# A change to a kernel

A Trainium2 kernel in raw Bass. Each change is traced through the code before it is run; then its result is given, and at the end why.

## The inputs

From the reference program:

~~~python
D_MODEL = 1024
BATCH = 1
SEQ = 256
DEPTH = 2
NORM_EPS = 1e-6
CONV_WIDTH = 4
DN_HEADS = 4
DN_HEAD_DIM = 128
DN_WIDTH = DN_HEADS * DN_HEAD_DIM
DN_CHUNK = 64
MB_HEADS = 4
MB_HEAD_DIM = 128
MB_WIDTH = MB_HEADS * MB_HEAD_DIM
MB_BLOCK = 256
MB_TOP_K = 3
MB_QUERY_BLOCK = 16
MB_SCALE = MB_HEAD_DIM ** -0.5
ROPE_THETA = 500000.0
ROPE_DIMS = MB_HEAD_DIM // 4
LRU_WIDTH = 512
LRU_GROUPS = 8
LRU_GROUP_DIM = LRU_WIDTH // LRU_GROUPS
LRU_C = 8.0
N_BRANCH = 3
FFN_HIDDEN = -(-8 * D_MODEL // (3 * 256)) * 256
IN_SPLIT_WIDTHS = (DN_WIDTH, DN_WIDTH, DN_WIDTH, DN_WIDTH, DN_HEADS, DN_HEADS,
                   MB_WIDTH, MB_WIDTH, MB_WIDTH, LRU_WIDTH, LRU_WIDTH, N_BRANCH * D_MODEL)
IN_COLS = sum(IN_SPLIT_WIDTHS)
kernel_name = 'hybrid_deltanet_moba_rglru_block'
~~~

The reference program's inputs, by name, type and shape:

~~~text
x: float32 [1, 256, 1024]
norm_mix: float32 [2, 1024]
w_in: float32 [2, 1024, 7688]
b_gate: float32 [2, 3072]
dn_conv: float32 [2, 4, 1536]
dn_a_log: float32 [2, 4]
dn_dt_bias: float32 [2, 4]
dn_norm: float32 [2, 128]
dn_out: float32 [2, 512, 1024]
mb_out: float32 [2, 512, 1024]
lru_conv_w: float32 [2, 4, 512]
lru_conv_b: float32 [2, 512]
lru_w_r: float32 [2, 8, 64, 64]
lru_b_r: float32 [2, 512]
lru_w_i: float32 [2, 8, 64, 64]
lru_b_i: float32 [2, 512]
lru_lambda: float32 [2, 512]
lru_out: float32 [2, 512, 1024]
w_o: float32 [2, 1024, 1024]
norm_ffn: float32 [2, 1024]
ffn_in: float32 [2, 1024, 5632]
ffn_down: float32 [2, 2816, 1024]
norm_final: float32 [1024]
~~~

## The kernel

This version passes the check below. Parts that the changes do not touch are left out, as marked.

~~~python
from contextlib import ExitStack
import numpy as np
import concourse.bass as bass
from concourse import mybir
F32 = mybir.dt.float32
F32R = mybir.dt.float32r
I32 = mybir.dt.int32
ALU = mybir.AluOpType
ACT = mybir.ActivationFunctionType
AX = mybir.AxisListType.X
P = 128
D = 1024
T = 256
L = 2
HEADS = 4
HD = 128
CHUNK = 64
NCH = T // CHUNK
TAPS = 4
EPS = 1e-6
FFN = 2816
KT = D // P
HALF = 1024
C_IN = 30
C_Y = 6
C_WO = 4
PAIRS = FFN // 256
C_FFN = 3 * PAIRS
CH = C_IN + C_Y + C_WO + C_FFN
NH = 2 * CH
FFN0 = C_IN + C_Y + C_WO
RING = 5
AHEAD = RING - 1
TQ, TK, TV, TMQ, TMK, TMV, TLX, TLY, TZ, TG = 0, 4, 8, 12, 16, 20, 24, 28, 32, 36
NT = 60
OFF = {}
def _place(names):
    at = 0
    for name, n in names:
        OFF[name] = at
        at += n
    return at
NPAR = _place([("wab", KT * 8), ("conv", 16 * TAPS), ("convb", 4), ("br", 4), ("bi", 4), ("lam", 4),
               ("dnorm", 1), ("bg", 24), ("alog", 4), ("dtb", 4), ("wr", 512), ("wi", 512)])
CON = {}
# ... lines 46 to 51 left out
NCON = _at
class Signal:
    def __init__(self, sem, name, known):
        self.sem, self.name = sem, name
        self.base, self.per, self.marks = known.get(name, (0, 0, {}))
        self.n, self.new, self.start = 0, {}, 0
        self.layer = None
    def up(self, step=None):
        self.n += 1
        if step is not None:
            self.new[step] = self.n
        return self.sem, 1
    def open_layer(self):
        self.start, self.n = self.n, 0
        self.pre, self.new = self.new, {}
    def at(self, l, step, prev=False):
        n = self.base + self.marks.get(step, 1)
        if prev:
            return self.sem, l * self.per + (n - self.per)
        return self.sem, l * self.per + n
    def last(self, l, back=0):
        return self.sem, (l * self.per + self.base if l is not None else 0) + self.n - back
    def learnt(self):
        return (self.start, self.n, self.new)
def build(nc, wstream, params, consts, norms, x_in, out, known):
    ctx = ExitStack()
    with ctx:
        def sb(name, shape, dt=F32):
            return ctx.enter_context(nc.sbuf_tensor(name, shape, dt))
        def sem(name):
            return ctx.enter_context(nc.semaphore(name))
# ... lines 83 to 87 left out
        alo = sb("alo", [P, KT, T], F32R)
        proj = sb("proj", [P, NT, T])
        bhi = sb("bhi", [P, 12, T], F32R)
        blo = sb("blo", [P, 12, T], F32R)
# ... lines 92 to 94 left out
        rstd = sb("rstd", [P, T])
        tmp = sb("tmp", [P, 2, 2 * T])
        tmq = sb("tmq", [P, 2 * T])
        Tm = sb("Tm", [P, 8, CHUNK])
        Rm = sb("Rm", [P, 8, CHUNK])
        attnT = sb("attnT", [P, 8, CHUNK])
        Vb = sb("Vb", [P, 8, HD])
        Kend = sb("Kend", [P, 8, HD])
        small = sb("small", [P, 300])
        wabh = sb("wabh", [P, KT * 8], F32R)
        wabl = sb("wabl", [P, KT * 8], F32R)
        bank = [ctx.enter_context(nc.psum_tensor(f"bank{i}", [P, 512], F32)) for i in range(8)]
        loaded_raw = [sem(f"loaded_raw{i}") for i in range(RING)]
        loaded_con, loaded_nrm, loaded_x, loaded_par = (sem(n) for n in ("loaded_con", "loaded_nrm", "loaded_x", "loaded_par"))
        loaded_last = sem("loaded_last")
        stored = sem("stored")
        PE = Signal(sem("tensor_done"), "pe", known)
        DV = Signal(sem("vector_done"), "dv", known)
        AC = Signal(sem("scalar_done"), "ac", known)
        signals = (PE, DV, AC)
        block = ctx.enter_context(nc.Block())
        def c_(name, n=None, p=slice(0, P)):
            return con[p, CON[name]:CON[name] + n]
        def p_(name, i=0, n=1, p=slice(0, P)):
            return par[p, OFF[name] + i:OFF[name] + i + n]
        sm = {}
        at = 0
# ... lines 122 to 128 left out
        def tiles(t, n, p=slice(0, P)):
            return proj[p, t:t + n, :]
        def flat(ap):
            return ap.rearrange("p a b -> p (a b)")
        def mat(t):
            return flat(tiles(t, 2)).rearrange("p (g c) -> p g c", g=8)
        def over(ap, n):
            return ap.unsqueeze(1).broadcast_to([ap.shape[0], n, ap.shape[1]])
        def each(ap, n):
            return ap.unsqueeze(2).broadcast_to([ap.shape[0], ap.shape[1], n])
        SQ, EG, E1, E2, LM, LT = 48, 44, 36, 38, 40, 42
        CM, XM = 8, 10
        PR, PT, VTOK = 48, 54, 44
        S0, WB, VN = 8, 16, 18
        XC, TR, TI, A0, UU, HS = 12, 52, 48, 24, 20, 52
        MIX = 0
        lower, upper = slice(0, 64), slice(64, 128)
        halves = ((0, lower), (1, upper))
        def Sst(i):
            return flat(tiles(S0 + 2 * i, 2)).rearrange("p (h e) -> p h e", h=HEADS)
        Wb = flat(tiles(WB, 2)).rearrange("p (h e) -> p h e", h=HEADS)
        vnb = flat(tiles(VN, 2)).rearrange("p (h e) -> p h e", h=HEADS)
        def b3(i, g):
            return bank[i][:, :].rearrange("p (g c) -> p g c", g=g)
        def ffn_of(c):
            i = c - FFN0
            if i < 2:
                return ("gate", "up")[i], 0
            if i == C_FFN - 1:
                return "down", PAIRS - 1
            j, r = divmod(i - 2, 3)
            return (("gate", j + 1), ("up", j + 1), ("down", j))[r]
        CONV_AT = (5, 6, 8, 10, 12, 15)
        uses = (NH - 1) // RING
        assert NH - 1 == uses * RING
        LAST = NH - 1
        XRAW, XSPLIT = 56, 4
        def raw_of(m):
            return flat(tiles(XRAW, 4)) if m == LAST else raw[:, m % RING, :]
        def whi_of(m):
            return flat(bhi[:, XSPLIT:XSPLIT + 4, :]) if m == LAST else whi[:, m % RING, :]
        def wlo_of(m):
            return flat(blo[:, XSPLIT:XSPLIT + 4, :]) if m == LAST else wlo[:, m % RING, :]
        def gate_bank(j):
            return bank[3 if j == 1 else 0]
        def in_bank(c):
            return bank[4 if c == 2 else c % 2]
        def landed(l, m, nxt=False):
            if m == LAST:
                return loaded_last, 16 * (l + 1)
            return loaded_raw[m % RING], 16 * (l * uses + m // RING + 1 + (uses if nxt else 0))
        def last_user(m):
            return LAST - RING + m
        @block.sync
        def _(sp):
            def load(g, m):
                sp.dma_start(raw_of(m), wstream[g, :, (m % 2) * HALF:(m % 2 + 1) * HALF]).then_inc(
                    loaded_last if m == LAST else loaded_raw[m % RING], 16)
            sp.dma_start(x[:, :, :], x_in).then_inc(loaded_x, 16)
            sp.dma_start(nrm[:, :], norms).then_inc(loaded_nrm, 16)
            for m in range(RING):
                load(m // 2, m)
            sp.dma_start(con[:, :], consts).then_inc(loaded_con, 16)
            with sp.Fori(0, L) as l:
                used = [AC.at(l, ("gates", 29), prev=True), DV.at(l, ("mixed", 3), prev=True)]
                used = [(s, sp.snap(v)) for s, v in used]
                for s, v in used:
                    sp.wait_ge(s, v)
                sp.dma_start(par[:, :], params[l]).then_inc(loaded_par, 16)
                for k in range(NH):
                    m = k + RING
                    chunk = sp.snap(l * CH + (m // 2 if m < NH else CH + (m - NH) // 2))
                    if k < AHEAD:
                        sp.wait_ge(*DV.at(l, ("lo_next", k), prev=True))
                    else:
                        sp.wait_ge(*DV.at(l, ("lo", k if m < NH else k - 1)))
                    load(chunk, m if m < NH else m - NH)
            for i in range(2):
                sp.wait_ge(*DV.at(L - 1, ("out", i)))
                sp.dma_start(out[:, 4 * i:4 * i + 4, :], x[:, 4 * i:4 * i + 4, :]).then_inc(stored, 16)
            sp.wait_ge(stored, 32)
            for m in range(RING):
                sp.wait_ge(*landed(L, m))
        @block.tensor
        def _(pe):
            def products(dst, wcol, m, hi, lo, first, last):
                pe.matmul(dst, whi_of(m)[:, wcol], hi, start=first, stop=False, skip_group_check=True)
                pe.matmul(dst, whi_of(m)[:, wcol], lo, start=False, stop=False, skip_group_check=True)
                return pe.matmul(dst, wlo_of(m)[:, wcol], hi, start=False, stop=last, skip_group_check=True)
            def wait_split(l, k):
                if k < AHEAD:
                    pe.wait_ge(*DV.at(l, ("lo_next", k), prev=True))
                else:
                    pe.wait_ge(*DV.at(l, ("lo", k)))
            def cols(j):
                return slice(j * P, (j + 1) * P)
            def by_output(l, k, dst, start_kt, act_wait=None):
                for i in range(4):
                    kt = start_kt + i
                    if act_wait is not None:
                        act_wait(kt)
                    if i == 3:
                        early_waits(l, k)
                    for n in range(2):
                        ins = products(dst[:, n * T:(n + 1) * T], cols(2 * i + n), k,
                                       ahi[:, kt, :], alo[:, kt, :], kt == 0 and n == 0, kt == KT - 1)
                ins.then_inc(*PE.up(("bulk", k)))
            def y_half(k, base):
                c = k // 2 - C_IN
                br = c % 3
                for i in range(2):
                    kt = (k % 2) * 2 + i
                    for n in range(4):
                        ins = products(bank[base + n // 2][:, (n % 2) * T:(n % 2 + 1) * T], cols(4 * i + n), k,
                                       bhi[:, 4 * br + kt, :], blo[:, 4 * br + kt, :],
                                       kt == 0 and n % 2 == 0, kt == 3)
                ins.then_inc(*PE.up(("bulk", k)))
            def by_contraction(k, hi, lo, first, last):
                for n in range(8):
                    ins = products(bank[4 + n // 2][:, (n % 2) * T:(n % 2 + 1) * T], cols(n), k, hi, lo,
                                   first and n % 2 == 0, last)
                    if last and n % 2:
                        ins.then_inc(*PE.up(("acc", k, n // 2)))
                if not last:
                    ins.then_inc(*PE.up(("bulk", k)))
                else:
                    PE.new[("bulk", k)] = PE.n
            def early_waits(l, k):
                if k == 18:
                    pe.wait_ge(*DV.at(l, "knorm"))
                if k == 20:
                    pe.wait_ge(*DV.at(l, "lmat"))
                if 24 <= k <= 33:
                    i, part = divmod(k - 24, 2)
                    pe.wait_ge(*DV.at(l, ("xcopy", i) if part else ("level", i)))
                if 34 < k <= 45 and (k - 34) % 3 == 1:
                    pe.wait_ge(*DV.at(l, ("w", (k - 34) // 3)))
            def exact(dst, lhsT, rhs, start=True, stop=True):
                return pe.matmul(dst, lhsT, rhs, start=start, stop=stop, skip_group_check=True)
            def norm_sum(l, step):
                pe.wait_ge(*DV.at(l, (step, "acc")))
                for m in range(2):
                    for i in range(2):
                        ins = exact(bank[2][:, m:m + 1], tmq[:, i * T + m * P:i * T + (m + 1) * P], c_("ones", 1), i == 0, i == 1)
                ins.then_inc(*PE.up((step, "sum")))
            def spread(dst, col, m):
                return exact(dst[:, m * P:(m + 1) * P], col.broadcast_to([P, P]), c_("ident", P))
            def norm_spread(l, step):
                pe.wait_ge(*DV.at(l, (step, "nr")))
                for m in range(2):
                    ins = spread(bank[2], sm["nr"][:, m:m + 1], m)
                ins.then_inc(*PE.up((step, "spread")))
            def side(l, k):
                if k == 2:
                    pe.wait_ge(loaded_con, 16)
                    norm_sum(l, "mix")
                    pe.wait_ge(*DV.at(l, "wab"))
                    dst = bank[3][0:8, 0:T]
                    for kt in range(KT):
                        w = slice(kt * 8, kt * 8 + 8)
                        pe.matmul(dst, wabh[:, w], ahi[:, kt, :], start=kt == 0, stop=False, skip_group_check=True)
                        pe.matmul(dst, wabh[:, w], alo[:, kt, :], start=False, stop=False, skip_group_check=True)
                        ins = pe.matmul(dst, wabl[:, w], ahi[:, kt, :], start=False, stop=kt == KT - 1, skip_group_check=True)
                    ins.then_inc(*PE.up("ab"))
                    norm_spread(l, "mix")
                if k == 3:
                    norm_spread(l, "mix")
                    pe.wait_ge(*DV.at(l, "abrows"))
                    for m in range(2):
                        ins = exact(bank[3][:, T + 8 * m:T + 8 * m + 8], proj[0:8, EG, m * P:(m + 1) * P], c_("ident", 8, slice(0, 8)))
                    ins.then_inc(*PE.up("abT"))
                if k == 9:
                    pe.wait_ge(*DV.at(l, "grow"))
                    exact(bank[3][:, 0:8], c_("tri", P), sm["g"])
# ... lines 303 to 307 left out
                if k == 12:
                    pe.wait_ge(*AC.at(l, ("sq", 3)))
                    for t in range(8):
                        ins = exact(bank[2][0:8, 0:T], c_("ecol", 64)[:, 8 * t:8 * t + 8], proj[:, SQ + t, :], t == 0, t == 7)
                    ins.then_inc(*PE.up("sumqk"))
                if k in (13, 48):
# ... lines 314 to 340 left out
                if k == 21:
                    pe.wait_ge(*DV.at(l, ("silu", 5)))
                    for g in range(8):
                        h, m = divmod(g, 2)
# ... lines 345 to 438 left out
                if k == 50:
# ... lines 440 to 443 left out
                    ins.then_inc(*PE.up("robc"))
            pe.nop().then_inc(PE.sem, max(PE.per, 1))
            PE.n = max(PE.per, 1)
            PE.open_layer()
            with pe.Fori(0, L) as l:
                for k in range(NH):
                    c, half = divmod(k, 2)
                    if c < FFN0:
                        wait_split(l, k)
                    elif half == 0:
                        wait_split(l, k + 1)
                    if c < C_IN:
                        if c > 2 and half == 0:
                            pe.wait_ge(*DV.at(l, ("evac", c - 2)))
                        aw = None
                        if c == 0:
                            aw = lambda kt: pe.wait_ge(*DV.at(l, ("mix", "lo", kt // 2), prev=True)) if kt % 2 == 0 else None
                        by_output(l, k, in_bank(c), 4 * half, aw)
                        side(l, k)
                    elif c < C_IN + C_Y:
                        i = c - C_IN
                        if half == 0:
                            if i == 0:
                                pe.wait_ge(*DV.at(l, ("evac", 29)))
                                pe.wait_ge(*DV.at(l, "dn_out"))
                            if i == 2:
                                pe.wait_ge(*DV.at(l, "lru_out"))
                            if i >= 2:
                                pe.wait_ge(*DV.at(l, ("y", i - 2)))
                        y_half(k, 2 * (i % 2))
                    elif c < FFN0:
                        i = k - 2 * (C_IN + C_Y)
                        if i == 0:
                            pe.wait_ge(*DV.at(l, ("mixed", 1)))
                        if i == 4:
                            pe.wait_ge(*DV.at(l, ("mixed", 3)))
                        by_contraction(k, ahi[:, i, :], alo[:, i, :], i == 0, i == KT - 1)
                    else:
                        kind, j = ffn_of(c)
                        if kind == "down":
                            if half == 0:
                                pe.wait_ge(*DV.at(l, ("hidden", j)))
                            t = 2 * (j % 2) + half
                            by_contraction(k, bhi[:, t, :], blo[:, t, :], j == 0 and half == 0, j == PAIRS - 1 and half == 1)
                        else:
                            if half == 0 and j > (kind == "gate"):
                                pe.wait_ge(*DV.at(l, (kind, j - 1)))
                            aw = None
                            if kind == "gate" and j == 0:
                                aw = lambda kt: pe.wait_ge(*DV.at(l, ("ffn", "lo", kt // 2))) if kt % 2 == 0 else None
                            by_output(l, k, bank[1] if kind == "up" else gate_bank(j), 4 * half, aw)
                            if kind == "gate" and j == 0 and half == 1:
                                norm_sum(l, "ffn")
                            if kind == "up" and j == 0 and half == 1:
                                norm_spread(l, "ffn")
            pe.wait_ge(*DV.at(L - 1, "last_acc"))
            for m in range(2):
                for i in range(2):
                    ins = exact(bank[2][:, m:m + 1], tmq[:, i * T + m * P:i * T + (m + 1) * P], c_("ones", 1), i == 0, i == 1)
            ins.then_inc(PE.sem, 1)
            pe.wait_ge(*DV.at(L - 1, "last_nr"))
            for m in range(2):
                ins = spread(bank[2], sm["nr"][:, m:m + 1], m)
            ins.then_inc(PE.sem, 1)
        PE_FINAL = PE.base + L * PE.per + 1
        @block.scalar
        def _(act):
            def hi(l, m, nxt=False):
                act.wait_ge(*landed(l, m, nxt))
                if l is not None and m >= RING:
                    act.wait_ge(*PE.at(l, ("bulk", m - RING)))
                elif l is not None and nxt:
                    act.wait_ge(*PE.at(l, ("bulk", last_user(m))))
                elif l is not None:
                    act.wait_ge(*PE.at(l, ("bulk", last_user(m)), prev=True))
                act.copy(whi_of(m), raw_of(m)).then_inc(*AC.up(("hi_next" if nxt or l is None else "hi", m)))
            def x_norm(l, step, nidx):
                def squares(p):
                    act.activation(tiles(SQ + 2 * p, 2), x[:, 2 * p:2 * p + 2, :], ACT.Square).then_inc(*AC.up((step, "sq", p)))
                for p in range(4):
                    if l is None:
                        if p == 0:
                            act.wait_ge(loaded_x, 16)
                            act.wait_ge(loaded_nrm, 16)
                    else:
                        act.wait_ge(*DV.at(l, (step, "x", p)))
                    for i in range(2):
                        act.activation(ahi[:, 2 * p + i, :], x[:, 2 * p + i, :], ACT.Copy,
                                       scale=nrm[:, bass.ds(nidx * KT + 2 * p + i, 1)]).then_inc(*AC.up())
                    AC.new[(step, "hi", p)] = AC.n
                    if p and l is not None:
                        squares(p - 1)
                if l is not None:
                    squares(3)
# ... lines 538 to 543 left out
            def side(l, k):
                if k == 0:
                    act.wait_ge(loaded_par, l * 16 + 16)
                    act.copy(wabh[:, :], p_("wab", 0, 64)).then_inc(*AC.up("wabh"))
                    act.activation(sm["anex"], p_("alog", 0, 4), ACT.Exp).then_inc(*AC.up("anex"))
                if k == 5:
                    act.wait_ge(*DV.at(l, "aabs"))
                    act.activation(sm["e"], sm["vabs"], ACT.Exp, scale=-1.0).then_inc(*AC.up())
                    act.activation(sm["bcol"], sm["bcol"], ACT.Tanh, scale=0.5).then_inc(*AC.up("aexp"))
                if k + 1 in CONV_AT:
                    c = CONV_AT.index(k + 1)
                    act.wait_ge(*DV.at(l, ("evac", c)))
                    if c >= 2:
                        act.wait_ge(*DV.at(l, ("silu", c - 2)))
                    for i in range(2):
                        act.activation(tmp[:, c % 2, i * T:(i + 1) * T], proj[:, 2 * c + i, :], ACT.Copy,
                                       scale=p_("conv", TAPS * (2 * c + i) + 3)).then_inc(*AC.up(("tap", c)))
                if k in CONV_AT:
                    c = CONV_AT.index(k)
                    act.wait_ge(*DV.at(l, ("conv", c)))
                    act.activation(tmq[:, :], tmp[:, c % 2, :], ACT.Tanh, scale=0.5).then_inc(*AC.up(("tanh", c)))
                if k - 1 in CONV_AT and k - 1 <= CONV_AT[3]:
                    c = CONV_AT.index(k - 1)
                    act.wait_ge(*DV.at(l, ("silu", c)))
                    act.activation(tiles(SQ + 2 * c, 2), tiles(2 * c, 2), ACT.Square).then_inc(*AC.up(("sq", c)))
                if k == 21:
                    act.wait_ge(*PE.at(l, "lt"))
                    act.copy(mat(LT), b3(2, 8)).then_inc(*AC.up("ltcopy"))
                if k in (22, 23):
                    name, dst, scale, b = (("vb", Vb, "mx", 4), ("kend", Kend, "kes", 6))[k - 22]
                    act.wait_ge(*PE.at(l, ("vT", "kT")[k - 22]))
                    for g in range(8):
                        act.activation(dst[:, g, :], b3(b + g // 4, 4)[:, g % 4, :], ACT.Copy, scale=sm[scale][:, g:g + 1]).then_inc(*AC.up(name))
                if k in (27, 28):
                    act.wait_ge(*DV.at(l, ("evac", k - 15)))
                    if k == 27:
                        act.wait_ge(*PE.at(l, "scores"))
                    for t in (0, 1) if k == 27 else (2, 3):
                        act.activation(proj[:, XC + t, :], proj[:, TLX + t, :], ACT.Identity, bias=p_("convb", t),
                                       scale=p_("conv", TAPS * (12 + t) + 3)).then_inc(*AC.up(("xtap", t // 2)))
                if k == 11:
                    act.wait_ge(*DV.at(l, "dif"))
                    act.activation(sm["egl"], proj_last(), ACT.Exp).then_inc(*AC.up())
                    for h in range(2):
                        act.activation(flat(tiles(EG + 2 * h, 2)), bank[4 + h][:, :], ACT.Exp).then_inc(*AC.up())
                    AC.new["eg"] = AC.n
                    act.activation(mat(E1), mat(E1), ACT.Exp).then_inc(*AC.up())
                    act.activation(mat(E2), mat(E2), ACT.Exp, scale=-1.0).then_inc(*AC.up())
                    act.activation(sm["kes"], sm["kes"], ACT.Exp).then_inc(*AC.up())
                    act.activation(sm["sneg"], sm["gcol"], ACT.Exp).then_inc(*AC.up("decays"))
                if k == 28:
                    act.wait_ge(*DV.at(l, "rowmax"))
                    pr = flat(tiles(PR, 6))
                    for g in range(8):
                        a, b = (g * P, g * P + P) if g < 4 else (512 + (g - 4) * T, 512 + (g - 3) * T)
                        act.activation(pr[:, a:b], pr[:, a:b], ACT.Exp, bias=sm["mx"][:, g:g + 1], scale=HD ** -0.5,
                                       accum_out=sm["rs"][:, g:g + 1]).then_inc(*AC.up())
                    AC.new["exp"] = AC.n
# ... lines 602 to 615 left out
                if k in (34, 35):
                    w, bs, dst, bias = (("wi", (5, 2), TI, "bih"), ("wr", (3, 4), TR, "brh"))[k - 34]
                    act.wait_ge(*PE.at(l, w))
                    for t in range(4):
                        act.activation(proj[:, dst + t, :], bank[bs[t // 2]][:, (t % 2) * T:(t % 2 + 1) * T], ACT.Tanh,
                                       bias=sm[bias][:, t:t + 1], scale=0.5).then_inc(*AC.up())
                    AC.new[("tanh_i", "tanh_r")[k - 34]] = AC.n
                if 36 <= k <= 45 and (k - 36) % 3 == 0:
# ... lines 624 to 627 left out
                if k == 36:
                    act.wait_ge(*AC.last(l))
                    for t in range(4):
                        act.activation(proj[:, A0 + t, :], proj[:, TR + t, :], ACT.Exp,
                                       bias=sm["sp4n"][:, t:t + 1], scale=sm["sp4n"][:, t:t + 1]).then_inc(*AC.up())
                if k == 37:
                    act.wait_ge(*AC.last(l))
                    for t in range(4):
                        act.activation(proj[:, TR + t, :], proj[:, TR + t, :], ACT.Tanh,
                                       bias=sm["sp2"][:, t:t + 1], scale=sm["sp2"][:, t:t + 1]).then_inc(*AC.up())
                    AC.new["a0"] = AC.n
                if k == 37:
                    act.wait_ge(*DV.at(l, ("evac", 17)))
                    act.activation(flat(tiles(TMV, 4)), flat(tiles(TZ, 4)), ACT.Tanh, scale=0.5).then_inc(*AC.up("tz"))
                if k == 40:
                    act.wait_ge(*DV.at(l, "lru_m"))
# ... lines 644 to 647 left out
                if k == 45:
                    act.wait_ge(*DV.at(l, "gelu_in"))
                    act.activation(tiles(TI, 4), tiles(TI, 4), ACT.Tanh, scale=float(np.sqrt(2 / np.pi))).then_inc(*AC.up("gelu_t"))
                if k == 46:
                    act.wait_ge(*PE.at(l, ("SU", 3)))
# ... lines 653 to 655 left out
                if k == 48:
                    act.wait_ge(*DV.at(l, "lru_f"))
                    act.activation(bhi[:, 8:12, :], tiles(TI, 4), ACT.Copy, scale=0.25).then_inc(*AC.up("lruhi"))
                if k == 52:
                    act.wait_ge(*DV.at(l, "dn_f"))
                    act.activation(bhi[:, 0:4, :], tiles(TMQ, 4), ACT.Copy).then_inc(*AC.up("dnhi"))
                c = (k - 2) // 2
                if k % 2 == 0 and 18 <= c <= 29:
                    act.wait_ge(*DV.at(l, ("evac", c)))
                    for i in range(2):
                        t = 2 * c + i
                        act.activation(proj[:, t, :], proj[:, t, :], ACT.Tanh, bias=sm["bgh"][:, t - TG:t - TG + 1],
                                       scale=0.5).then_inc(*AC.up())
                    AC.new[("gates", c)] = AC.n
                if 66 <= k <= 72 and (k - 66) % 6 == 0:
                    for f in range(2):
                        i = 2 * ((k - 66) // 6) + f
                        act.wait_ge(*DV.at(l, ("mixf", i)))
                        act.activation(ahi[:, 2 * i:2 * i + 2, :], tiles(MIX + 2 * i, 2), ACT.Copy, scale=0.5).then_inc(*AC.up(("mixhi", i)))
                if k == 2 * FFN0:
                    x_norm(l, "ffn", l * 2 + 1)
                if k > 2 * FFN0 and k % 2 == 0:
                    kind, j = ffn_of(k // 2 - 1)
                    s = 8 * (j % 2)
                    for i in (0,) if (kind, j) == ("up", 0) else (j,) if kind == "gate" and j else ():
                        act.wait_ge(*DV.at(l, ("gate", i)))
                        act.activation(tiles(8 * (i % 2) + 2, 2), tiles(8 * (i % 2), 2), ACT.Tanh, scale=0.5).then_inc(*AC.up(("ftanh", i)))
                    if kind == "up":
                        act.wait_ge(*DV.at(l, ("hidf", j)))
                        act.activation(bhi[:, 2 * (j % 2):2 * (j % 2) + 2, :], tiles(s + 6, 2), ACT.Copy, scale=0.5).then_inc(*AC.up(("hidhi", j)))
            def proj_last():
                return sm["egl"]
            x_norm(None, "mix", 0)
            AC.first = dict(AC.new)
            act.wait_ge(AC.sem, AC.n)
            act.nop().then_inc(AC.sem, max(AC.per, 1))
            AC.n += max(AC.per, 1)
            AC.open_layer()
# ... lines 694 to 705 left out
        def _(dv):
            def step(ins, name=None):
                ins.then_inc(*DV.up(name))
                return DV.n
            def settle(l, back=0):
                dv.wait_ge(*DV.last(l, back))
            def lo(l, m, nxt=False):
                if l is None:
                    dv.wait_ge(AC.sem, AC.first[("hi_next", m)])
                else:
                    dv.wait_ge(*AC.at(l, ("hi_next" if nxt else "hi", m)))
                dv.tensor_tensor(wlo_of(m), raw_of(m), whi_of(m), ALU.subtract)\
                  .then_inc(*DV.up(("lo_next" if nxt or l is None else "lo", m)))
            def rsqrt(l, src, y, n, scale, eps, done):
                w, u = sm["n0"][:, 0:n], sm["n1"][:, 0:n]
                step(dv.tensor_scalar(w if len(src.shape) == 2 else w.rearrange("p (t m) -> p t m", m=2), src, scale, eps, ALU.mult, ALU.add))
                settle(l)
                step(dv.tensor_scalar(y.bitcast(I32), w.bitcast(I32), -0.5, float(0x5F3759DF), ALU.mult, ALU.add))
                for i in range(3):
                    settle(l)
                    step(dv.scalar_tensor_tensor(out=u, in0=y, scalar=-0.5, in1=y, op0=ALU.mult, op1=ALU.mult))
                    settle(l)
                    step(dv.tensor_tensor(u, u, w, ALU.mult))
                    settle(l)
                    step(dv.scalar_tensor_tensor(out=y, in0=u, scalar=1.5, in1=y, op0=ALU.add, op1=ALU.mult), done if i == 2 else None)
            def log1p(l, e, s, s2, acc):
                step(dv.tensor_scalar(s2, e, 2.0, None, ALU.add))
                settle(l)
                step(dv.reciprocal(acc, s2))
                settle(l)
                step(dv.tensor_tensor(s, e, acc, ALU.mult))
                settle(l)
                step(dv.tensor_tensor(s2, s, s, ALU.mult))
                settle(l)
                step(dv.tensor_scalar(acc, s2, 1.0 / 15, 1.0 / 13, ALU.mult, ALU.add))
                settle(l)
                step(dv.tensor_tensor(acc, acc, s2, ALU.mult))
                for c in (11, 9, 7, 5, 3):
                    settle(l)
                    step(dv.scalar_tensor_tensor(out=acc, in0=acc, scalar=1.0 / c, in1=s2, op0=ALU.add, op1=ALU.mult))
                settle(l)
                step(dv.scalar_tensor_tensor(out=acc, in0=acc, scalar=1.0, in1=s, op0=ALU.add, op1=ALU.mult))
                settle(l)
                step(dv.tensor_scalar(acc, acc, 2.0, None, ALU.mult))
            def conv(l, srcs, dsts, ws, done):
                for s in (1, 2, 3):
                    for i in range(2):
                        if s > 1:
                            settle(l, 1)
                        step(dv.scalar_tensor_tensor(out=dsts[i][:, s:T], in0=srcs[i][:, 0:T - s], scalar=par[:, ws[i] + 3 - s:ws[i] + 4 - s],
                                                     in1=dsts[i][:, s:T], op0=ALU.mult, op1=ALU.add), done)
            def x_add(l, step_name, k, p):
                dv.wait_ge(*PE.at(l, ("acc", k, p)))
                step(dv.tensor_tensor(flat(x[:, 2 * p:2 * p + 2, :]), bank[4 + p][:, :], flat(x[:, 2 * p:2 * p + 2, :]), ALU.add),
                     (step_name, "x", p))
            def x_norm(l, name, nidx, p):
                if l is None:
                    dv.wait_ge(AC.sem, AC.first[(name, "hi", p)])
                else:
                    dv.wait_ge(*AC.at(l, (name, "hi", p)))
                for i in range(2):
                    step(dv.scalar_tensor_tensor(out=alo[:, 2 * p + i, :], in0=x[:, 2 * p + i, :],
                                                 scalar=nrm[:, bass.ds(nidx * KT + 2 * p + i, 1)],
                                                 in1=ahi[:, 2 * p + i, :].bitcast(F32), op0=ALU.mult, op1=ALU.subtract))
                DV.new[(name, "lo", p)] = DV.n
            def x_update(l, name, k, nidx):
                for p in range(5):
                    if p < 4:
                        x_add(l, name, k, p)
                    if p >= 1:
                        x_norm(l, name, nidx, p - 1)
            def add_squares(l, name, done, prev=False):
                dv.wait_ge(*AC.at(l, (name, "sq", 1), prev=prev))
                step(dv.tensor_tensor(tmq[:, :], flat(tiles(SQ, 2)), flat(tiles(SQ + 2, 2)), ALU.add))
                for p in (2, 3):
                    dv.wait_ge(*AC.at(l, (name, "sq", p), prev=prev))
                    settle(l)
                    step(dv.tensor_tensor(tmq[:, :], tmq[:, :], flat(tiles(SQ + 2 * p, 2)), ALU.add), done)
            def rnorm(l, name):
                dv.wait_ge(*PE.at(l, (name, "sum")))
                rsqrt(l, bank[2][:, 0:2], sm["nr"], 2, 1.0 / D, EPS, (name, "nr"))
            def rstd_copy(l, name):
                dv.wait_ge(*PE.at(l, (name, "spread")))
                step(dv.tensor_copy(rstd[:, :], bank[2][:, 0:T]), (name, "rstd"))
            def evacuate(l, k):
                for c in (0, 1) if k == 4 else (k // 2 - 1,) if k % 2 == 0 and k > 4 and k // 2 <= C_IN else ():
                    dv.wait_ge(*PE.at(l, ("bulk", 2 * c + 1)))
                    if c == 0:
                        settle(l)
                    step(dv.tensor_tensor(tiles(2 * c, 2), in_bank(c)[:, :].rearrange("p (a b) -> p a b", a=2),
                                          over(rstd[:, :], 2), ALU.mult), ("evac", c))
            def side(l, k):
                if k == 0:
                    add_squares(l, "mix", ("mix", "acc"), prev=True)
                    dv.wait_ge(loaded_par, l * 16 + 16)
                    dv.wait_ge(*AC.at(l, "wabh"))
                    step(dv.tensor_tensor(wabl[:, :], p_("wab", 0, 64), wabh[:, :], ALU.subtract), "wab")
                    step(dv.tensor_scalar(sm["v"][:, 0:4], p_("lam", 0, 4), -1.0, None, ALU.mult))
                    step(dv.tensor_scalar(sm["brh"], p_("br", 0, 4), 0.5, None, ALU.mult))
                    step(dv.tensor_scalar(sm["bih"], p_("bi", 0, 4), 0.5, None, ALU.mult))
                    step(dv.tensor_scalar(sm["bgh"], p_("bg", 0, 24), 0.5, None, ALU.mult))
                    step(dv.tensor_scalar(sm["nwh"], p_("dnorm"), 0.5, None, ALU.mult))
                    dv.wait_ge(*AC.at(l, "anex"))
                    step(dv.tensor_scalar(sm["anex"], sm["anex"], -1.0, None, ALU.mult))
                if k == 2:
                    dv.wait_ge(*PE.at(l, "ab"))
                    step(dv.tensor_copy(proj[0:8, EG, :], bank[3][0:8, 0:T]), "abrows")
                if k == 4:
                    dv.wait_ge(*PE.at(l, "abT"))
                    ab = bank[3][:, T:T + 16].rearrange("p (m j h) -> p j h m", m=2, j=2)
                    az, bz = (a.rearrange("p (h m) -> p h m", m=2) for a in (sm["v"][:, 4:12], sm["bcol"]))
                    step(dv.tensor_tensor(az, ab[:, 0], over(sm["nr"], 4), ALU.mult))
                    step(dv.tensor_tensor(bz, ab[:, 1], over(sm["nr"], 4), ALU.mult))
                    settle(l)
                    step(dv.tensor_tensor(az, az, each(p_("dtb", 0, 4), 2), ALU.add))
                    settle(l)
                    step(dv.tensor_scalar(sm["s"], sm["v"], -1.0, None, ALU.mult))
                    settle(l)
                    step(dv.tensor_tensor(sm["vabs"], sm["v"], sm["s"], ALU.max), "aabs")
                if k == 6:
                    dv.wait_ge(*AC.at(l, "aexp"))
                    log1p(l, sm["e"], sm["s"], sm["s2"], sm["acc"])
                    step(dv.tensor_scalar(sm["bcol"], sm["bcol"], 0.5, 0.5, ALU.mult, ALU.add))
                    settle(l)
                    step(dv.scalar_tensor_tensor(out=sm["acc"], in0=sm["v"], scalar=0.0, in1=sm["acc"], op0=ALU.max, op1=ALU.add))
                    settle(l)
                    step(dv.tensor_tensor(sm["g"].rearrange("p (h m) -> p h m", m=2), sm["acc"][:, 4:12].rearrange("p (h m) -> p h m", m=2),
                                          each(sm["anex"], 2), ALU.mult), "grow")
                    step(dv.tensor_scalar(sm["sp2"], sm["acc"][:, 0:4], 2.0, None, ALU.mult))
                    step(dv.tensor_scalar(sm["sp4n"], sm["acc"][:, 0:4], -4.0, None, ALU.mult))
                if k in (16, 17):
                    if k == 17:
                        dv.wait_ge(*DV.at(l, ("evac", 7)))
                    dv.wait_ge(*PE.at(l, ("rbc", k - 16)))
                    for i in range(2):
                        t = flat(tiles(4 * (k - 16) + 2 * i, 2))
                        step(dv.tensor_tensor(t, t, bank[(6, 4)[k - 16] + i][:, :], ALU.mult), "knorm")
                if k - 1 in CONV_AT:
                    c = CONV_AT.index(k - 1)
                    dv.wait_ge(*AC.at(l, ("tanh", c)))
                    step(dv.scalar_tensor_tensor(out=flat(tiles(2 * c, 2)), in0=tmq[:, :], scalar=1.0, in1=tmp[:, c % 2, :],
                                                 op0=ALU.add, op1=ALU.mult), ("silu", c))
                if k in CONV_AT:
                    c = CONV_AT.index(k)
                    dv.wait_ge(*AC.at(l, ("tap", c)))
                    conv(l, [proj[:, 2 * c + i, :] for i in range(2)], [tmp[:, c % 2, i * T:(i + 1) * T] for i in range(2)],
                         [OFF["conv"] + TAPS * (2 * c + i) for i in range(2)], ("conv", c))
                if k == 11:
                    dv.wait_ge(*PE.at(l, "gbc"))
                    step(dv.tensor_copy(sm["gcol"], bank[3][:, 0:8]))
                    settle(l)
                    for a, pa in halves:
                        for b in range(2):
                            gb = b3(4 + b, 4)[pa, :, 64 * a:64 * a + 64]
                            gs = slice(4 * b, 4 * b + 4)
                            step(dv.tensor_tensor(mat(LM)[pa, gs, :], gb, each(sm["gcol"][pa, gs], CHUNK), ALU.subtract))
                            step(dv.tensor_tensor(sm["kes"][pa, gs], gb[:, :, 63], sm["gcol"][pa, gs], ALU.subtract))
# ... lines 863 to 1041 left out
                if k % 2 == 0 and 0 <= c < C_Y:
                    hf, br = divmod(c, 3)
                    dv.wait_ge(*PE.at(l, ("bulk", k - 1)))
                    if c == 0:
                        dv.wait_ge(*AC.at(l, ("gates", 29)))
                    for i in range(2):
                        f = 4 * hf + 2 * i
                        g, mx = flat(tiles(TG + 8 * br + f, 2)), flat(tiles(MIX + f, 2))
                        dst = mx if br == 0 else g
                        step(dv.scalar_tensor_tensor(out=dst, in0=g, scalar=1.0, in1=bank[2 * (c % 2) + i][:, :],
                                                     op0=ALU.add, op1=ALU.mult), ("y", c))
                    if br:
                        settle(l)
                        for i in range(2):
                            f = 4 * hf + 2 * i
                            g, mx = flat(tiles(TG + 8 * br + f, 2)), flat(tiles(MIX + f, 2))
                            step(dv.tensor_tensor(mx, mx, g, ALU.add), ("mixf", 2 * hf + i))
                    if br == 2:
                        for i in range(2):
                            q = 2 * hf + i
                            dv.wait_ge(*AC.at(l, ("mixhi", q)))
                            step(dv.scalar_tensor_tensor(out=alo[:, 2 * q:2 * q + 2, :], in0=tiles(MIX + 2 * q, 2), scalar=0.5,
                                                         in1=ahi[:, 2 * q:2 * q + 2, :].bitcast(F32), op0=ALU.mult, op1=ALU.subtract),
                                 ("mixed", q))
                if k == 2 * FFN0:
                    x_update(l, "ffn", 2 * FFN0 - 1, l * 2 + 1)
                    add_squares(l, "ffn", ("ffn", "acc"))
                if k > 2 * FFN0 and k % 2 == 0:
                    kind, j = ffn_of(k // 2 - 1)
                    s = 8 * (j % 2)
                    if kind != "down":
                        dv.wait_ge(*PE.at(l, ("bulk", k - 1)))
                    for i in (0,) if (kind, j) == ("up", 0) else (j,) if kind == "gate" and j else ():
# ... lines 1075 to 1090 left out
            HSM = UU
            for p in range(4):
                x_norm(None, "mix", 0, p)
            for m in range(AHEAD):
                lo(None, m)
            DV.first = dict(DV.new)
            dv.wait_ge(DV.sem, DV.n)
            dv.nop().then_inc(DV.sem, max(DV.per, 1))
            DV.n += max(DV.per, 1)
            DV.open_layer()
            with dv.Fori(0, L) as l:
                for k in range(NH):
                    if k in (3, 2 * FFN0 + 2):
                        rnorm(l, "mix" if k == 3 else "ffn")
                    if k in (4, 2 * FFN0 + 4):
                        rstd_copy(l, "mix" if k == 4 else "ffn")
                    evacuate(l, k)
                    side(l, k)
                    if k == 2 * FFN0 - 1:
                        continue
                    if k == 2 * FFN0:
                        lo(l, k - 1 + AHEAD)
                    if k + AHEAD < NH:
                        lo(l, k + AHEAD)
                    else:
                        lo(l, k + AHEAD - NH, True)
                x_update(l, "mix", NH - 1, l * 2 + 2)
            DV.n_end = DV.n
            dv.wait_ge(*AC.at(L, ("mix", "sq", 1), prev=True))
            step(dv.tensor_tensor(tmq[:, :], flat(tiles(SQ, 2)), flat(tiles(SQ + 2, 2)), ALU.add))
            for p in (2, 3):
                dv.wait_ge(*AC.at(L, ("mix", "sq", p), prev=True))
                settle(L - 1)
                step(dv.tensor_tensor(tmq[:, :], tmq[:, :], flat(tiles(SQ + 2 * p, 2)), ALU.add), "last_acc")
            dv.wait_ge(PE.sem, PE_FINAL)
            rsqrt(L - 1, bank[2][:, 0:2], sm["nr"], 2, 1.0 / D, EPS, "last_nr")
            dv.wait_ge(PE.sem, PE_FINAL + 1)
            for kt in range(KT):
                step(dv.scalar_tensor_tensor(out=x[:, kt, :], in0=x[:, kt, :], scalar=nrm[:, 2 * L * KT + kt:2 * L * KT + kt + 1],
# ... lines 1130 to 1133 left out
def _columns(w):
    return np.concatenate([w[:, :, 0:1536], w[:, :, 2056:4616], w[:, :, 1536:2048], w[:, :, 4616:]], axis=2)
def _constants():
    con = np.zeros((P, NCON), np.float32)
    def put(name, a):
        con[:a.shape[0], CON[name]:CON[name] + a.shape[1]] = a
# ... lines 1140 to 1147 left out
    half = HD // 8
# ... lines 1149 to 1159 left out
    def level(r, c, s):
        return ((r // (2 * s) == c // (2 * s)) & (r % (2 * s) >= s) & (c % (2 * s) < s)).astype(np.float32)
# ... lines 1162 to 1165 left out
def kernel(x, norm_mix, w_in, b_gate, dn_conv, dn_a_log, dn_dt_bias, dn_norm, dn_out, mb_out,
# ... lines 1167 to 1170 left out
    A = np.asarray
# ... lines 1172 to 1189 left out
    def put(name, a):
        par[:, :a.shape[1], OFF[name]:OFF[name] + a.shape[2]] = a
    def tiled(a, n):
        return A(a).reshape(L, n, P).transpose(0, 2, 1)
# ... lines 1194 to 1216 left out
    for _ in range(3):
        nc = bacc.Bacc("TRN2", target_bir_lowering=False, num_devices=1)
        args = [nc.dram_tensor(n, a.shape, mybir.dt.from_np(a.dtype), kind="ExternalInput").ap() for n, a in arrays.items()]
        o = nc.dram_tensor("out_dram", (P, KT, T), F32, kind="ExternalOutput").ap()
# ... lines 1221 to 1225 left out
~~~

## The check

Each version is built for the chip and then run in the instruction-level simulator with its race detector on. The run must end, and the outputs must be finite and agree with the reference within bounds. A version can fail by a data race, a semaphore race, a deadlock, NaN or inf, wrong values, a read of memory that it has not written, or a refusal by the build. The simulator fills memory that was never written with NaN and refuses most reads of bytes that still belong to an earlier tile.

## Change 1, to the kernel above

~~~diff
--- before.py
+++ after.py
@@ -105,7 +105,8 @@
         wabl = sb("wabl", [P, KT * 8], F32R)
         bank = [ctx.enter_context(nc.psum_tensor(f"bank{i}", [P, 512], F32)) for i in range(8)]
         loaded_raw = [sem(f"loaded_raw{i}") for i in range(RING)]
-        loaded_con, loaded_nrm, loaded_x, loaded_par = (sem(n) for n in ("loaded_con", "loaded_nrm", "loaded_x", "loaded_par"))
+        loaded_x = [sem(f"loaded_x{i}") for i in range(4)]
+        loaded_con, loaded_nrm, loaded_par = (sem(n) for n in ("loaded_con", "loaded_nrm", "loaded_par"))
         loaded_last = sem("loaded_last")
         stored = sem("stored")
         PE = Signal(sem("tensor_done"), "pe", known)
@@ -158,7 +159,7 @@
                 return "down", PAIRS - 1
             j, r = divmod(i - 2, 3)
             return (("gate", j + 1), ("up", j + 1), ("down", j))[r]
-        CONV_AT = (5, 6, 8, 10, 12, 15)
+        CONV_AT = (5, 6, 7, 9, 11, 15)
         uses = (NH - 1) // RING
         assert NH - 1 == uses * RING
         LAST = NH - 1
@@ -169,6 +170,8 @@
             return flat(bhi[:, XSPLIT:XSPLIT + 4, :]) if m == LAST else whi[:, m % RING, :]
         def wlo_of(m):
             return flat(blo[:, XSPLIT:XSPLIT + 4, :]) if m == LAST else wlo[:, m % RING, :]
+        def y_bank(i):
+            return 2 * ((i + 1) % 2)
         def gate_bank(j):
             return bank[3 if j == 1 else 0]
         def in_bank(c):
@@ -184,8 +187,9 @@
             def load(g, m):
                 sp.dma_start(raw_of(m), wstream[g, :, (m % 2) * HALF:(m % 2 + 1) * HALF]).then_inc(
                     loaded_last if m == LAST else loaded_raw[m % RING], 16)
-            sp.dma_start(x[:, :, :], x_in).then_inc(loaded_x, 16)
             sp.dma_start(nrm[:, :], norms).then_inc(loaded_nrm, 16)
+            for p in range(4):
+                sp.dma_start(x[:, 2 * p:2 * p + 2, :], x_in[:, 2 * p:2 * p + 2, :]).then_inc(loaded_x[p], 16)
             for m in range(RING):
                 load(m // 2, m)
             sp.dma_start(con[:, :], consts).then_inc(loaded_con, 16)
@@ -282,6 +286,7 @@
                 if k == 2:
                     pe.wait_ge(loaded_con, 16)
                     norm_sum(l, "mix")
+                if k == 1:
                     pe.wait_ge(*DV.at(l, "wab"))
                     dst = bank[3][0:8, 0:T]
                     for kt in range(KT):
@@ -463,14 +468,15 @@
                     elif c < C_IN + C_Y:
                         i = c - C_IN
                         if half == 0:
+                            if i < 2:
+                                pe.wait_ge(*DV.at(l, ("evac", 28 + i)))
                             if i == 0:
-                                pe.wait_ge(*DV.at(l, ("evac", 29)))
                                 pe.wait_ge(*DV.at(l, "dn_out"))
                             if i == 2:
                                 pe.wait_ge(*DV.at(l, "lru_out"))
                             if i >= 2:
                                 pe.wait_ge(*DV.at(l, ("y", i - 2)))
-                        y_half(k, 2 * (i % 2))
+                        y_half(k, y_bank(i))
                     elif c < FFN0:
                         i = k - 2 * (C_IN + C_Y)
                         if i == 0:
@@ -492,7 +498,7 @@
                             if kind == "gate" and j == 0:
                                 aw = lambda kt: pe.wait_ge(*DV.at(l, ("ffn", "lo", kt // 2))) if kt % 2 == 0 else None
                             by_output(l, k, bank[1] if kind == "up" else gate_bank(j), 4 * half, aw)
-                            if kind == "gate" and j == 0 and half == 1:
+                            if kind == "up" and j == 0 and half == 0:
                                 norm_sum(l, "ffn")
                             if kind == "up" and j == 0 and half == 1:
                                 norm_spread(l, "ffn")
@@ -523,8 +529,8 @@
                 for p in range(4):
                     if l is None:
                         if p == 0:
-                            act.wait_ge(loaded_x, 16)
                             act.wait_ge(loaded_nrm, 16)
+                        act.wait_ge(loaded_x[p], 16)
                     else:
                         act.wait_ge(*DV.at(l, (step, "x", p)))
                     for i in range(2):
@@ -550,14 +556,6 @@
                     act.wait_ge(*DV.at(l, "aabs"))
                     act.activation(sm["e"], sm["vabs"], ACT.Exp, scale=-1.0).then_inc(*AC.up())
                     act.activation(sm["bcol"], sm["bcol"], ACT.Tanh, scale=0.5).then_inc(*AC.up("aexp"))
-                if k + 1 in CONV_AT:
-                    c = CONV_AT.index(k + 1)
-                    act.wait_ge(*DV.at(l, ("evac", c)))
-                    if c >= 2:
-                        act.wait_ge(*DV.at(l, ("silu", c - 2)))
-                    for i in range(2):
-                        act.activation(tmp[:, c % 2, i * T:(i + 1) * T], proj[:, 2 * c + i, :], ACT.Copy,
-                                       scale=p_("conv", TAPS * (2 * c + i) + 3)).then_inc(*AC.up(("tap", c)))
                 if k in CONV_AT:
                     c = CONV_AT.index(k)
                     act.wait_ge(*DV.at(l, ("conv", c)))
@@ -581,7 +579,15 @@
                     for t in (0, 1) if k == 27 else (2, 3):
                         act.activation(proj[:, XC + t, :], proj[:, TLX + t, :], ACT.Identity, bias=p_("convb", t),
                                        scale=p_("conv", TAPS * (12 + t) + 3)).then_inc(*AC.up(("xtap", t // 2)))
-                if k == 11:
+                if k + 1 in CONV_AT:
+                    c = CONV_AT.index(k + 1)
+                    act.wait_ge(*DV.at(l, ("evac", c)))
+                    if c >= 2:
+                        act.wait_ge(*DV.at(l, ("silu", c - 2)))
+                    for i in range(2):
+                        act.activation(tmp[:, c % 2, i * T:(i + 1) * T], proj[:, 2 * c + i, :], ACT.Copy,
+                                       scale=p_("conv", TAPS * (2 * c + i) + 3)).then_inc(*AC.up(("tap", c)))
+                if k == 12:
                     act.wait_ge(*DV.at(l, "dif"))
                     act.activation(sm["egl"], proj_last(), ACT.Exp).then_inc(*AC.up())
                     for h in range(2):
@@ -822,7 +828,7 @@
                     step(dv.tensor_scalar(sm["s"], sm["v"], -1.0, None, ALU.mult))
                     settle(l)
                     step(dv.tensor_tensor(sm["vabs"], sm["v"], sm["s"], ALU.max), "aabs")
-                if k == 6:
+                if k == 8:
                     dv.wait_ge(*AC.at(l, "aexp"))
                     log1p(l, sm["e"], sm["s"], sm["s2"], sm["acc"])
                     step(dv.tensor_scalar(sm["bcol"], sm["bcol"], 0.5, 0.5, ALU.mult, ALU.add))
@@ -850,7 +856,7 @@
                     dv.wait_ge(*AC.at(l, ("tap", c)))
                     conv(l, [proj[:, 2 * c + i, :] for i in range(2)], [tmp[:, c % 2, i * T:(i + 1) * T] for i in range(2)],
                          [OFF["conv"] + TAPS * (2 * c + i) for i in range(2)], ("conv", c))
-                if k == 11:
+                if k == 12:
                     dv.wait_ge(*PE.at(l, "gbc"))
                     step(dv.tensor_copy(sm["gcol"], bank[3][:, 0:8]))
                     settle(l)
@@ -1048,7 +1054,7 @@
                         f = 4 * hf + 2 * i
                         g, mx = flat(tiles(TG + 8 * br + f, 2)), flat(tiles(MIX + f, 2))
                         dst = mx if br == 0 else g
-                        step(dv.scalar_tensor_tensor(out=dst, in0=g, scalar=1.0, in1=bank[2 * (c % 2) + i][:, :],
+                        step(dv.scalar_tensor_tensor(out=dst, in0=g, scalar=1.0, in1=bank[y_bank(c) + i][:, :],
                                                      op0=ALU.add, op1=ALU.mult), ("y", c))
                     if br:
                         settle(l)
@@ -1100,7 +1106,7 @@
             DV.open_layer()
             with dv.Fori(0, L) as l:
                 for k in range(NH):
-                    if k in (3, 2 * FFN0 + 2):
+                    if k in (3, 2 * FFN0 + 3):
                         rnorm(l, "mix" if k == 3 else "ffn")
                     if k in (4, 2 * FFN0 + 4):
                         rstd_copy(l, "mix" if k == 4 else "ffn")
~~~

### Trace

1. The hunks, in order.
- Semaphores: `loaded_x` becomes a list of four; `loaded_con, loaded_nrm, loaded_par` stay single.
- `CONV_AT` goes from (5, 6, 8, 10, 12, 15) to (5, 6, 7, 9, 11, 15); `tmp`, `tmq` and the SQ tiles are involved.
- `y_bank(i) = 2 * ((i + 1) % 2)` is new; banks 0 to 3.
- Sync: `nrm` is loaded first, then four loads of `x`, two column tiles each.
- Tensor `side`: `if k == 1:` is inserted after `norm_sum(l, "mix")`; banks 2 and 3, `wabh`, `wabl`.
- Tensor Y part: waits for `("evac", 28 + i)` when i < 2, and `y_half(k, y_bank(i))`.
- Tensor FFN: `norm_sum(l, "ffn")` moves to the first half of up 0.
- Scalar: `x_norm` waits for `loaded_x[p]`; the tap block moves down; the decays move from k 11 to 12.
- Vector: log1p block 6 to 8; `gbc` block 11 to 12; the y reader uses `y_bank(c)`; the FFN `rnorm` moves one k later.

2. The list of semaphores. The scalar waits `loaded_nrm` at p = 0 and `loaded_x[p]` for every p, before reading `x[:, 2p+i, :]`. Each semaphore has one transfer raising it by 16, so 16 means that all of that transfer landed. The vector's first read of `x` comes after `AC.first[(name, "hi", p)]`, an increment issued behind the same wait. The first reads of `x` and `nrm` are covered.

3. The tensor `side` hunk. Is everything under the new `if k == 1:` able to run at k = 1? The unchanged lines below the insertion belong to the new block down to the next `if`. They are `pe.wait_ge(*DV.at(l, "wab"))`, the 24 small matmuls into `bank[3][0:8, 0:T]`, `ins.then_inc(*PE.up("ab"))`, and also `norm_spread(l, "mix")`, which stood after "ab" at k = 2. No hunk removes that line. A second `norm_spread(l, "mix")` stands under `if k == 3:`.

So the tensor queue now holds: k = 0 bulk; k = 1 bulk, "ab" products, spread; k = 2 bulk, `norm_sum`; k = 3 bulk, spread, "abT".

4. What does the spread at k = 1 wait for? `pe.wait_ge(*DV.at(l, (step, "nr")))`, with step "mix". The only raiser of that name is `rnorm(l, "mix")`, which the vector loop runs at k = 3: `if k in (3, 2 * FFN0 + 3)`. `rnorm` begins with `dv.wait_ge(*PE.at(l, (name, "sum")))`. The name `("mix", "sum")` comes from `norm_sum`'s `ins.then_inc(*PE.up((step, "sum")))`, issued by the tensor engine at k = 2, behind the spread of k = 1.

5. Real numbers for the first trip, l = 0, counted from the layer's base. PE increments: bulk 0 is 1, bulk 1 is 2, "ab" is 3, spread at k = 1 is 4, bulk 2 is 5, "sum" is 6. The vector needs base + 6 in `rnorm`. The tensor engine has raised base + 3 and stands at its wait for "nr", so the fourth to sixth cannot come.

Could the threshold for "nr" be met by other increments of the vector? `DV.new[step] = self.n` records the exact position in the vector's own count. That position is the last of the rsqrt steps, issued after the wait for "sum". The vector's increments before it, from sides 0 to 2 and `lo`, are all earlier in the count. It is not met early.

Could a different build pass soften the numbers? `at` gives a default of 1 for an unknown step, but `for _ in range(3)` rebuilds with learnt marks. Both names are learnt from the issue order above, and the trip count does not depend on the values. The seam is in the learnt order itself.

6. Do both engines reach these waits in layer 0, or does something fail before? Tensor at k = 0: `wait_split` and the `("mix", "lo", ...)` waits with prev=True are met by the prologue. At k = 1 `("lo_next", 1)` is likewise from the prologue, as AHEAD is 4. "wab" is raised by vector side 0, whose waits on others ahead of it are the squares, `loaded_par` and "wabh". `par` is loaded by sync after the waits with prev=True, which the initial `nop` increments meet. Scalar side 0 gives "wabh".

Vector at k = 2 waits for "ab", count 3, which is raised. The splits on the way, `lo(l, 4)` to `lo(l, 6)`, need the scalar's "hi" marks. For m = 5 and 6 these wait for bulk 0 and bulk 1, both raised. So the vector arrives at k = 3 and stops in `rnorm`. Scalar stalls at `hi` for bulk 2, and sync behind it. No engine can release another.

Before the change the same spread stood behind `norm_sum` in the k = 2 block, so "sum" was already out when "nr" was awaited. That order is what the inserted line breaks.

7. `con` at k = 1. The spread reads `c_("ident", P)`, and `pe.wait_ge(loaded_con, 16)` is now at k = 2, later in the queue. It would be an unordered read against the load, but its matmul sits behind the wait for "nr", which never ends. It is not met.

8. The remaining places, briefly. Y banks: i = 0 writes banks 2 and 3, i = 1 banks 0 and 1, and the reader uses `y_bank(c)` alike. `in_bank(28)` is 0 and `in_bank(29)` is 1. Half 0 of i = 0 waits evac 28 only, and half 0 of i = 1 waits evac 29 before touching banks 0 and 1. The matching holds; other users of banks 2 and 3 are partly in left-out lines.

9. FFN sum: it is issued at up 0, half 0, which is k = 2 * FFN0 + 2, and its reader at 2 * FFN0 + 3; the spread is at the same k on the tensor side, after the sum. No cycle there. All of this lies beyond the stall.

10. CONV_AT: c = 2 now has its tap at k = 6, its conv at 7 and its tanh at 7. The tap waits for silu 0, which the vector issues at k = 6, and for evac 2, also at k = 6. The scalar's k = 6 tanh 1 now precedes that tap in its queue. This too comes after k = 3.

11. Weighing. One fault is certain on every schedule: in layer 0 the tensor engine at k = 1 waits for "nr", the vector at k = 3 waits for "sum", and "sum" is queued behind the tensor's wait. The possible race on `con` is hidden behind it, and nothing earlier in the printed lines is unordered. The forecast is that the run stops without ending, with a deadlock reported.

Verdict before the run: it deadlocks (chance of passing: 3 in 100).

### Result

The version deadlocked.

~~~text
DeadlockException: Deadlock detected!
simulate(): machine quiescent with 15 timeline(s) still parked — deadlock:
  Core 0: DVE waits for PE, PE waits for DVE.
  The program has branches, so an instruction said to be still to come may never run.
  Core 0: DVE is stuck at I-7677 (TensorScalarPtr, kernel.py:727): tensor_done (Sem114) is 201 and must be >= 204. PE I-1455 (Matmult, kernel.py:221) adds 1 on each pass of its loop, and PE is stuck in that loop at I-1519; 199 more instructions would add to it.
  Core 0: PE is stuck at I-1519 (Matmult, kernel.py:271): vector_done (Sem115) is 555 and must be >= 566. DVE I-7621 (TensorTensor, kernel.py:785) adds 1 on each pass of its loop, and DVE is stuck in that loop at I-7677; 550 more instructions would add to it.
  Core 0: SP is stuck at I-9671 (FusedRegOps, just before kernel.py:188): vector_done (Sem115) is 555 and must be >= 567. DVE I-7621 (TensorTensor, kernel.py:785) adds 1 on each pass of its loop, and DVE is stuck in that loop at I-7677; 550 more instructions would add to it.
  Core 0: PL is stuck at I-9659 (EventSemaphore): barrier_Pool_Activ
~~~

## Trying a fix

Steps 3 to 5 found it: `tensor_done` 201 against 204 is the missing "sum" (`rnorm`), and `vector_done` 555 against 566 is the 11 steps of `rsqrt` that PE awaits for "nr". The spread at k = 1 must go; the one under `if k == 3:` follows "sum" and suffices.

~~~diff
--- before.py
+++ after.py
@@ -296,5 +296,4 @@
                         ins = pe.matmul(dst, wabl[:, w], ahi[:, kt, :], start=False, stop=kt == KT - 1, skip_group_check=True)
                     ins.then_inc(*PE.up("ab"))
-                    norm_spread(l, "mix")
                 if k == 3:
                     norm_spread(l, "mix")
~~~

Without that line the tensor queue raises "ab" at k = 1 and "sum" at k = 2, then awaits "nr" at k = 3, behind `loaded_con` as well, so the cycle and the unordered read of `con` both go. `rstd_copy` awaits the remaining spread, and the marks are learnt anew. The moved taps, Y banks and FFN sum show no cycle in printed lines. The decays now read banks 4 and 5 at k = 12; whether left-out lines guard their next writer is the main risk. Chance of passing: 82 in 100.

The patched version passed the check.

The pass confirms that the deleted call closed the cycle. The patch cures the fault and gives up no part of the change: "ab" stays at k = 1. The forecast's "unordered read of `con`" is false: "nr" follows "sum", which follows the wait on `loaded_con`. Its doubt about banks 4 and 5 concerned left-out lines and is settled in the simulator only; the patched version was not run on a chip.

## Why change 1 failed

The rule that decides comes from the code: each engine's waits stand in its program order, so a wait must not need something issued later in the same queue. Before the change, `norm_sum` stood ahead of the spread in one block. The Trainium skill's page on debugging hangs names unsatisfiable semaphore waits as a cause of hangs, so a chip would hang too (not run).

The trace in hindsight. The forecast was right, by the true cause; steps 3 to 5 decided it. Step 7 is false in "It would be an unordered read against the load", as is step 11's "possible race on `con`": "nr" follows "sum", and "sum" follows `pe.wait_ge(loaded_con, 16)`, so any met wait for "nr" orders that read. The patched version's pass in the simulator also settles there step 8's doubt about left-out users of banks 2 and 3.

To carry over. When an `if` line is inserted into the middle of a block, list every line that falls under the new condition. For each wait among them, check that its producer does not, directly or through other engines, wait on something issued later in the same queue.
